# A change to a kernel

A Trainium2 kernel in raw Bass. Each change is traced through the code before it is run; then its result is given, and at the end why.

## The inputs

From the reference program:

~~~python
D_MODEL = 1024
BATCH = 1
SEQ = 1024
DEPTH = 1
DEC_BATCH = 8
DEC_SEQ = 8
PAST_LEN = 2048
PAGE_SIZE = 128
HEAD_DIM = 64
N_FOX_HEADS = 8
DIL_PATTERNS = ((128, 1), (512, 4), (2048, 16))
DIL_HEADS_PER_GROUP = 4
N_DIL_HEADS = DIL_HEADS_PER_GROUP * len(DIL_PATTERNS)
W_FOX = N_FOX_HEADS * HEAD_DIM
W_DIL = N_DIL_HEADS * HEAD_DIM
W_DIL_OUT = DIL_HEADS_PER_GROUP * HEAD_DIM
IN_SIZES = (W_FOX, W_FOX, W_FOX, N_FOX_HEADS, W_DIL, W_DIL, W_DIL, D_MODEL, D_MODEL)
D_IN = sum(IN_SIZES)
N_MEM = 256
N_XHEADS = 4
XHEAD_DIM = D_MODEL // N_XHEADS
D_FF = 2816
CONV_W = 3
ROPE_THETA = 10000.0
RMS_EPS = 1e-6
Q_BLOCK = 128
FGATE_BIAS_MEAN = 3.0
kernel_name = 'fox_dilated_gated_hybrid_step'
~~~

The reference program's inputs, by name, type and shape:

~~~text
x_prompt: float32 [1, 1024, 1024]
x_sample: float32 [8, 8, 1024]
mem_prompt: float32 [1, 256, 1024]
cache_fox_kv: float32 [160, 1, 128, 2, 8, 64]
cache_fox_logf: float32 [160, 1, 128, 8]
page_table: int32 [8, 16]
cache_win128_kv: float32 [1, 8, 128, 2, 4, 64]
cache_win512_kv: float32 [1, 8, 512, 2, 4, 64]
cache_win2048_kv: float32 [1, 8, 2048, 2, 4, 64]
cache_mem_kv: float32 [1, 8, 256, 2, 4, 256]
cache_ffn_conv: float32 [1, 8, 2, 5632]
g_mix: float32 [1, 1024]
w_in: float32 [1, 1024, 5896]
b_fgate: float32 [1, 8]
w_br_fox: float32 [1, 512, 1024]
w_br_dil: float32 [1, 256, 1024]
w_mix_out: float32 [1, 1024, 1024]
g_xattn: float32 [1, 1024]
g_mem: float32 [1, 1024]
w_xq: float32 [1, 1024, 1024]
w_xkv: float32 [1, 1024, 2048]
w_xo: float32 [1, 1024, 1024]
g_ffn: float32 [1, 1024]
w_up: float32 [1, 1024, 5632]
w_conv: float32 [1, 3, 5632]
b_conv: float32 [1, 5632]
w_down: float32 [1, 2816, 1024]
g_final: float32 [1024]
~~~

## The kernel

This version passes the check below. Parts that the changes do not touch are left out, as marked.

~~~python
from contextlib import ExitStack
import numpy as np
import concourse.bass as bass
from concourse import mybir
F32 = mybir.dt.float32
I32 = mybir.dt.int32
ALU = mybir.AluOpType
ACT = mybir.ActivationFunctionType
AX = mybir.AxisListType.X
P = 128
D = 1024
KD = D // P
S = 1024
NQ = S // P
NB, NS = 8, 8
# ... lines 16 to 19 left out
NPG = PAST // PAGE
# ... lines 21 to 110 left out
def build(nc, I, O, TAB):
    with ExitStack() as ctx:
        arena = ctx.enter_context(nc.sbuf_tensor("arena", [P, SBUF_COLS], F32))
# ... lines 114 to 135 left out
        def nth(stage, name, n):
            return stage["s"][name], stage["z"][name] + n
# ... lines 138 to 200 left out
        def norm(pfx, tiles, src, gname, dst, col0, xs, junk, load=None, ready=None, ring=3):
            s, z = again("norm", "squared rooted inverted scaled turned kept", lambda n: len(tiles))
# ... lines 203 to 227 left out
        def norm_dve(dve, n):
            s, z, c0, T, g = n["s"], n["z"], n["col0"], n["tiles"], n["g"]
            def keep(i):
# ... lines 231 to 237 left out
                last.then_inc(s["kept"], 1)
# ... lines 239 to 251 left out
        def norm_pe(pe, n):
            s, z = n["s"], n["z"]
            for i, (t, r) in enumerate(n["tiles"]):
                pe.wait_ge(s["scaled"], z["scaled"] + i + 1)
                if i >= 2:
                    pe.wait_ge(s["kept"], z["kept"] + i - 1)
# ... lines 258 to 291 left out
        def foxproj2_sp(sp):
            sp.wait_ge(fp["computed"], TT)
            sp.dma_start(wA, w_in[:, :, O_FQ:O_FQ + 512]).then_inc(fp["wv_in"], 16)
        def foxproj_pe(pe):
            pe.wait_ge(*nth(n1, "kept", TT))
# ... lines 297 to 638 left out
        for g in range(NG):
            totals = dict(vstored=16 * n_vstores(g), **{
                f"stored{x}": 16 * (stored_before(g, NQ + x) + (NB if x == NQ % 2 else 0)) for x in range(2)})
            s, z = again("dil", "computed rope_a rope_b rope_c roped v_copied turned kept stored0 "
# ... lines 643 to 684 left out
        def dil_turn(pe, g, t):
            s, z, r = dp[g]["s"], dp[g]["z"], rows_of(t)
            pe.wait_ge(s["roped"], z["roped"] + t + 1)
            if t >= 2:
                pe.wait_ge(s["kept"], z["kept"] + t - 1)
# ... lines 690 to 725 left out
        def dilproj_act(act, g):
# ... lines 727 to 730 left out
            for t in range(TT + 1):
# ... lines 732 to 740 left out
                if u < NQ:
                    v = bank.rearrange("p (j t) -> p j t", j=4)
                    act.activation(QTd[:, :, u * P:(u + 1) * P], v[:, 0:2, :], ACT.Copy, scale=QSCALE)
                    act.activation(KTd[:, :, u * P:(u + 1) * P], v[:, 2:4, :], ACT.Copy).then_inc(s["kept"], 1)
                else:
# ... lines 746 to 751 left out
                    last.then_inc(s["kept"], 1)
# ... lines 753 to 790 left out
        def dilatt_pe(pe, g):
            pe.wait_ge(*nth(dp[g], "kept", TT))
# ... lines 793 to 872 left out
        def paged(turns, groups, R, kts, s_sb, p_blocks, p_keep, pv, v_parts, o_ps, o_sb, o_blocks, stats, take_out, tail_at,
# ... lines 874 to 881 left out
            totals = dict(turned=NB * nt, kept_even=(NB * nt + 1) // 2, kept_odd=NB * nt // 2, scored=NB * len(gl),
                          drained=NB * nd, p_turned=NB * nps, p_kept=NB * nps, made=NB * made)
            s, z = again("pages", "turned kept_even kept_odd scored drained maxed expd p_turned p_kept inverted "
# ... lines 885 to 903 left out
            for b in range(NB):
                order = [x for k, bb, x in sched if k == "S" and bb == b]
# ... lines 906 to 914 left out
        def pages_pe(pe, a, k_ready, v_ready):
            s, z, R = a["s"], a["z"], a["R"]
            n_d = 0
            for what, b, i in a["sched"]:
# ... lines 919 to 926 left out
                elif what == "S":
# ... lines 928 to 934 left out
                    if g["first"]:
                        if n_d >= 2:
                            pe.wait_ge(s["drained"], z["drained"] + n_d - 1)
# ... lines 938 to 976 left out
        def turn_keep(eng, a, b, i, copy):
# ... lines 978 to 980 left out
            G = b * a["nkt"] + next(x for x, t in enumerate(sorted(need)) if t > i)
            if G >= 2:
                eng.wait_ge(*nth(a, "scored", a["scored_by"][G - 2]))
            t = a["turns"](b)[i]
            copy(t["dst"](a["kts"][G % 2]), t["src"](banks[n % 2])).then_inc(a["s"]["kept_odd" if n % 2 else "kept_even"], 1)
# ... lines 986 to 996 left out
        def pages_dve(dve, a, make=None):
            s, z, R = a["s"], a["z"], a["R"]
            n_d = 0
            for what, b, i in a["sched"]:
# ... lines 1001 to 1005 left out
                elif what == "S" and a["groups"](b, None)[i]["drain"] is not None:
# ... lines 1007 to 1011 left out
                    if add is None:
                        dve.tensor_copy(x[:, at:at + width], bank)
                        dve.tensor_reduce(a["GM"][0:R, b, k:k + 1], bank, AX, ALU.max).then_inc(s["drained"], 1)
                    else:
                        if a["add_ready"] is not None:
                            a["add_ready"](dve, b, i)
                        dve.tensor_tensor_reduce(x[:, at:at + width], bank, add, 1.0, NEG, ALU.add, ALU.max,
                                                 a["GM"][0:R, b, k:k + 1]).then_inc(s["drained"], 1)
                    n_d += 1
                elif what == "M":
                    dve.wait_ge(s["drained"], z["drained"] + (b + 1) * a["nd"])
# ... lines 1023 to 1033 left out
                    last.then_inc(s["p_kept"], 1)
                elif what == "V" and i == a["v_parts"] - 1:
                    dve.wait_ge(s["inverted"], z["inverted"] + b + 1)
                    dve.wait_ge(s["mixed"], z["mixed"] + b + 1)
                    if b:
                        dve.wait_ge(s["o_turned"], z["o_turned"] + b)
                    dve.tensor_scalar(a["o_sb"][0:R, :], a["o_ps"], a["L"][0:R, b:b + 1], None, ALU.mult).then_inc(s["scaled"], 1)
                elif what == "O":
                    dve.wait_ge(s["o_turned"], z["o_turned"] + b + 1)
                    for dst, src in a["take_out"](b, banks[5]):
                        last = dve.tensor_copy(dst, src)
                    last.then_inc(s["taken"], 1)
        def count_scores(a):
            a["scored_at"] = {x: n + 1 for n, x in enumerate((b, i) for k, b, i in a["sched"] if k == "S")}
            return a
        def pages_over(eng, a):
            eng.wait_ge(*nth(a, "taken", NB))
        def pair_out(oT, J):
            def out(b, bank):
                for a in range(2):
                    cols = bank[64 * a:64 * a + 64, 0:32 * J].rearrange("p (j x) -> p j x", x=32)
                    yield oT[64 * a:64 * a + 64, 0:J, S + b * NS:S + (b + 1) * NS], cols[:, :, NS * a:NS * a + NS]
            return out
        v_fox = take(2 * NPG * 512, f0).rearrange("p (b n c) -> p b n c", b=2, n=NPG)
        k_fox = take(3 * 512, f0 + 16384).rearrange("p (n c) -> p n c", n=3)
        kts_f = [take(2048, f0 + 17920 + 2048 * i).rearrange("p (j c) -> p j c", j=4) for i in range(2)]
        SF = PAST + P
        s_fox = [take(SF, f0 + 22016 + SF * i) for i in range(2)]
        bias_f = take(PAST, f0 + 26368).rearrange("p (g c) -> p g c", g=4)
        biasT = take(PAST, f0 + 28416)
        PT_f = take((NPG + 1) * 64, f0 + 30464).rearrange("p (n j c) -> p n j c", j=4, c=16)
        vn_f = take(512, f0 + 31552)
        tab_f = take(NB * SM + P, f0 + 32064)
        newadd = tab_f[:, 0:NB * SM].rearrange("p (b c) -> p b c", b=NB)
        pick_head = tab_f[0:HF, NB * SM:]
        ktn_f = take(4 * SM, f0 + 32704).rearrange("p (j c) -> p j c", j=4)
        o_fox = take(P, f0 + 32960)
        stats_f = take(NB * (2 + 5), f0 + 33088)
        biasN = take(SM, f0 + 33144)
        kn_f = take(512, f0 + 33208)
        lfs = take(NPG * SM, f0 + 22016).rearrange("p (n c) -> p n c", n=NPG)
        lf_all = take(NPG * SM, f0 + 33760).rearrange("p (n c) -> p n c", n=NPG)
        s_ptab = sem("page_table_loaded")
        s_lf = sem("past_log_forgets_loaded")
        fb = sems("foxbias", "suffix cleared summed kept new_kept new_in new_turned new_spread")
        s_bias = [sem(f"fox_bias_rows_spread{g}") for g in range(4)]
        fk_in = [sem(f"fox_k_page_in{i}") for i in range(3)]
        fv_in = [sem(f"fox_v_pages_in{i}") for i in range(2)]
        kv_pool = I["cache_fox_kv"].rearrange("n l s v h d -> n (l s) v (h d)")
        lf_pool = I["cache_fox_logf"].rearrange("n l s h -> n (l s) h")
        def lf_sp(sp):
            sp.dma_start(ptab[:, :], I["page_table"].rearrange("b n -> (b n)").unsqueeze(0)).then_inc(s_ptab, 16)
            sp.wait_ge(s_ptab, 16)
            for n in range(NB * NPG):
                pid = sp.value_load(ptab[0:1, n:n + 1], min_val=0, max_val=N_POOL - 1)
                b, p = n // NPG, n % NPG
                sp.dma_start(lf_all[:, p, b * HF:(b + 1) * HF],
                             lf_pool[bass.ds(pid, 1), :, :].rearrange("o s h -> (o s) h")).then_inc(s_lf, 16)
        def spread_bias(sp, b, G):
            for j in range(4):
                rows = biasT[b * HF + 2 * j:b * HF + 2 * j + 2, 512 * G:512 * (G + 1)]
                sp.dma_start(bias_f[32 * j:32 * j + 16, G, :],
                             rows.unsqueeze(1).to_broadcast([2, NS, 512])).then_inc(s_bias[G], 16)
        def foxpages_sp(sp):
            sp.wait_ge(cb["second"], 4)
            sp.wait_ge(*nth(dp[NG - 1], "vstored", 16 * n_vstores(NG - 1)))
            for x in range(2):
                sp.wait_ge(*nth(dp[NG - 1], f"stored{x}", 16 * (stored_before(NG - 1, NQ + x) + (NB if x == NQ % 2 else 0))))
            sp.wait_ge(s_foxout, FOXOUT)
            sp.wait_ge(fp["kstored0"], 16 * 5)
            sp.wait_ge(fp["kstored1"], 16 * 4)
            sp.dma_start(kn_f[0:SM, :], kv_new_s[:, 0, :]).then_inc(fb["new_in"], 16)
            sp.dma_start(tab_f, TAB["fox_sample"]).then_inc(fb["new_in"], 16)
            sp.dma_start(vn_f[0:SM, :], kv_new_s[:, 1, :]).then_inc(fb["new_in"], 16)
            for m in range(NB * NPG):
                b, p = m // NPG, m % NPG
                if m >= 3:
                    sp.wait_ge(*nth(pg_fox, "turned", m - 2))
                rows = pool_rows(sp, m)
                sp.dma_start(k_fox[:, m % 3, :], rows[:, 0, :]).then_inc(fk_in[m % 3], 16)
# ... lines 1114 to 1128 stand in the diff
        def fox_turns(b):
            return [dict(blocks=[k_fox[:, (b * NPG + p) % 3, j * P:(j + 1) * P] for j in range(4)],
                         dst=lambda kt, p=p: kt[:, :, (p % 4) * P:(p % 4 + 1) * P],
                         src=lambda bank: bank.rearrange("p (j c) -> p j c", j=4)) for p in range(NPG)]
        def fox_groups(b, kt):
            out = []
            for G in range(NPG // 4):
                mms = [] if kt is None else [(32 * j, 0, 512, qbF[:, j, b, :], kt[:, j, :], True, True) for j in range(4)]
                out.append(dict(turned=4 * (G + 1), first=True, mms=mms, drain=(G * 512, 512, bias_f[:, G, :])))
            out.append(dict(turned=None, first=True, drain=(PAST, SM, newadd[:, b, :]),
                            mms=[(32 * j, 0, SM, qbF[:, j, b, :], ktn_f[:, j, :], True, True) for j in range(4)]))
            return out
        def fox_pv(b):
            for p in range(NPG + 1):
                v = v_fox[:, b % 2, p, :] if p < NPG else vn_f
                yield [(banks[6][32 * j:32 * j + 16, 0:P], PT_f[:, p, j, :], v[:, j * P:(j + 1) * P], p == 0, p == NPG)
                       for j in range(4)]
        def fox_p_keep(i, bank):
            n = min(4, NPG + 1 - 4 * i)
            v = bank[:, 0:n * P].rearrange("p (n j c) -> p n j c", j=4, c=32)
            yield PT_f[:, 4 * i:4 * i + n, :, :], v[:, :, :, 0:16], None
        def fox_add_ready(eng, b, i):
            if i < 4:
                eng.wait_ge(s_bias[i], 64 * (b + 1))
        pg_fox = count_scores(paged(fox_turns, fox_groups, P, kts_f, s_fox, NPG + 1, fox_p_keep, fox_pv, 4, banks[6][:, 0:P],
                                    o_fox, 1, stats_f, pair_out(oTf, 4), 4, add_ready=fox_add_ready))
        def foxpages_pe(pe):
            pe.wait_ge(cb["second"], 4)
            pe.wait_ge(s_lf, 16 * NB * NPG)
            pe.wait_ge(fb["suffix"], NPG)
            for p in range(NPG):
                out = psum[0:SM, p * P:(p + 1) * P]
                pe.matmul(out, lf_all[:, p, :], cst["after"], start=True, stop=False)
                last = pe.matmul(out, lfs[:, p, :], ones, start=False, stop=True)
            pe.matmul(banks[4][0:HF, 0:SM], lfn[0:SM, NQ, :], cst["new_sum"][0:SM, :], start=True,
                      stop=True).then_inc(fb["summed"], 1)
            pe.wait_ge(fb["new_in"], 48)
            for j in range(4):
                last = pe.transpose(banks[5][:, j * SM:(j + 1) * SM], kn_f[0:SM, j * P:(j + 1) * P], ident[0:SM, 0:SM])
            last.then_inc(fb["new_turned"], 1)
            pe.wait_ge(fb["new_kept"], 1)
            pe.matmul(banks[7][:, 0:SM], pick_head, biasN[0:HF, :], start=True, stop=True).then_inc(fb["new_spread"], 1)
            pe.wait_ge(fb["kept"], 3)
            pages_pe(pe, pg_fox, lambda e, b, i: e.wait_ge(fk_in[(b * NPG + i) % 3], 16 * ((b * NPG + i) // 3 + 1)),
                     lambda e, b: e.wait_ge(fv_in[b % 2], 16 * NPG * (b // 2 + 1)))
        def foxpages_act(act):
            act.wait_ge(fb["summed"], 1)
            act.activation(biasT[0:SM, 1024:2048], psum[0:SM, 1024:2048], ACT.Copy).then_inc(fb["kept"], 1)
            pages_act(act, pg_fox)
        def foxpages_dve(dve):
            dve.wait_ge(s_lf, 16 * NB * NPG)
            dve.memset(lfs[:, NPG - 1, :], 0.0).then_inc(fb["suffix"], 1)
            for n, p in enumerate(range(NPG - 2, -1, -1)):
                dve.wait_ge(fb["suffix"], n + 1)
                dve.tensor_tensor(lfs[:, p, :], lfs[:, p + 1, :], lf_all[:, p + 1, :], ALU.add).then_inc(fb["suffix"], 1)
            dve.memset(bias_f, 0.0)
            dve.memset(vn_f[SM:P, :], 0.0)
            dve.wait_ge(fb["summed"], 1)
            dve.tensor_copy(biasN[0:HF, :], banks[4][0:HF, 0:SM]).then_inc(fb["new_kept"], 1)
            dve.tensor_copy(biasT[0:SM, 0:1024], psum[0:SM, 0:1024]).then_inc(fb["kept"], 1)
            for i in range(2):
                dve.memset(s_fox[i][:, PAST + SM:], 0.0)
            dve.wait_ge(fb["new_turned"], 1)
            dve.tensor_copy(ktn_f, banks[5][:, 0:4 * SM].rearrange("p (j c) -> p j c", j=4)).then_inc(fb["kept"], 1)
            dve.wait_ge(fb["new_in"], 48)
            dve.wait_ge(fb["new_spread"], 1)
            dve.tensor_tensor(newadd, newadd, banks[7][:, 0:SM].unsqueeze(1).to_broadcast([P, NB, SM]),
                              ALU.add).then_inc(fb["cleared"], 1)
            dve.wait_ge(fb["cleared"], 1)
            pages_dve(dve, pg_fox)
        DPG, RD = 13, 64
        kv_dil = take(2 * DPG * 512, f0).rearrange("p (b n v c) -> p b n v c", b=2, n=DPG, v=2)
        kts_d = [take(1024, f0 + 13312 + 1024 * i).rearrange("p (j c) -> p j c", j=2) for i in range(2)]
        s_dil = [take(512, f0 + 15360 + 512 * i) for i in range(2)]
        qz = [take(384, f0 + 16384 + 384 * i).rearrange("p (j n c) -> p j n c", j=2, c=16) for i in range(2)]
        PT_own = take(64, f0 + 17152).rearrange("p (x j c) -> p x j c", x=2, j=2)
        PT_mask = take(384, f0 + 17216).rearrange("p (n j c) -> p n j c", j=2, c=16)
        vn_d = take(NB * 256, f0 + 17600).rearrange("p (b c) -> p b c", b=NB)
        kn_d = take(NG * 256, f0 + 19648).rearrange("p (g c) -> p g c", g=NG)
        ktn_d = take(NG * 2 * SM, f0 + 20416).rearrange("p (g j c) -> p g j c", g=NG, j=2)
# ... lines 1209 to 1214 left out
        dn2 = sems("winnew", "in cleared turned kept")
        W0 = (0, 1, 5, 13)
        def dilpages_sp(sp):
            for b in range(NB):
                if b < 2:
                    sp.wait_ge(*nth(pg_fox, "mixed", NB - 1 + b))
# ... lines 1221 to 1227 left out
                if b == 0:
                    pages_over(sp, pg_fox)
                    sp.dma_start(tab_d, TAB["win_sample"]).then_inc(dn2["in"], 16)
                    sp.wait_ge(dn2["cleared"], 1)
                    for g, (w, _) in enumerate(WINS):
                        new = O[f"win{w}_s"][0, :, w - NS:w].rearrange("b s v h d -> b s v (h d)")
                        for bb in range(NB):
                            sp.dma_start(kn_d[bb * NS:(bb + 1) * NS, g, :], new[bb, :, 0, :]).then_inc(dn2["in"], 16)
# ... lines 1236 to 1284 left out
        def dilpages_pe(pe):
            pages_over(pe, pg_fox)
# ... lines 1287 to 1292 left out
            pe.wait_ge(dn2["kept"], 1)
            pages_pe(pe, pg_dil, lambda e, b, i: e.wait_ge(dk_in[b % 2], 16 * NG * (b // 2 + 1)),
                     lambda e, b: e.wait_ge(dv_in[b % 2], 16 * NG * (b // 2 + 1)))
        def dilpages_act(act):
            pages_over(act, pg_fox)
            pages_act(act, pg_dil)
        def dilpages_dve(dve):
            pages_over(dve, pg_fox)
# ... lines 1301 to 1305 left out
            dve.tensor_copy(ktn_d.rearrange("p g j c -> p (g j c)"), banks[5][:, 0:NG * 2 * SM]).then_inc(dn2["kept"], 1)
# ... lines 1307 to 1319 left out
        def gates_sp(sp):
            for q in range(4):
                if q == 0:
                    pages_over(sp, pg_fox)
# ... lines 1324 to 1425 left out
        cx = sems("cross", "computed copied turned kept w_in0 w_in1 kvstored")
# ... lines 1427 to 1442 left out
        def cross_pe(pe):
            norm_pe(pe, n2)
            pe.wait_ge(*nth(n2, "kept", TT))
            norm_pe(pe, nm_)
            pe.wait_ge(*nth(nm_, "kept", 2))
# ... lines 1448 to 1457 left out
            for v in range(4):
                t, h = v // 2, v % 2
                pe.wait_ge(cx["copied"], 4)
                if v >= 2:
                    pe.wait_ge(cx["kept"], v - 1)
# ... lines 1463 to 1491 left out
        def cross_dve(dve):
# ... lines 1493 to 1495 left out
            for v in range(4):
                t, h = v // 2, v % 2
                dve.wait_ge(cx["turned"], v + 1)
                dve.tensor_copy(KTm[:, 4 * h:4 * h + 4, t * P:(t + 1) * P],
                                banks[6 + v % 2].rearrange("p (j t) -> p j t", j=4)).then_inc(cx["kept"], 1)
# ... lines 1501 to 1520 left out
        def crossatt(eng, run):
            eng.wait_ge(cx["copied"], 32)
            eng.wait_ge(cx["computed"], 32)
            eng.wait_ge(cx["kept"], 4)
# ... lines 1525 to 1615 left out
        def mlp_pe(pe):
            norm_pe(pe, n3)
            pe.wait_ge(*nth(n3, "kept", TT))
# ... lines 1619 to 1637 left out
        def mlp_act(act):
            norm_act(act, n3)
            act.wait_ge(*nth(n3, "scaled", TT))
            act.wait_ge(*nth(n3, "kept", TT))
# ... lines 1642 to 1698 left out
        cv = sems("convout", "turned kept stored0 stored1")
        def convout_pe(pe, q):
# ... lines 1701 to 1704 left out
            else:
                pe.wait_ge(cv["kept"], q)
# ... lines 1707 to 1709 left out
        def convout_act(act):
            act.wait_ge(mp["computed"], NU2)
            for q in range(4):
# ... lines 1713 to 1715 left out
                act.activation(cvo[q % 2][0:18, :], psum[0:18, 2048:2048 + 11 * P], ACT.Copy).then_inc(cv["kept"], 1)
        def convout_pool(pool):
            for q in range(4):
                pool.wait_ge(cv["kept"], q + 1)
# ... lines 1720 to 1729 left out
        ln = dict(s=ln_s, z=ln_z)
        s_out = sem("y_ready")
        s_y = sem("y_stored")
        def down_sp(sp):
            sp.wait_ge(mp["computed"], NU2)
            sp.dma_start(wd[0], w_dn[:, :, 0:256]).then_inc(dn_["w_in0"], 16)
            sp.wait_ge(mp["tap2"], 2 * NU2)
            sp.wait_ge(mp["tailed"], 2 * NU2)
            sp.wait_ge(mp["gated"], NU2)
            sp.dma_start(wd[1], w_dn[:, :, 256:512]).then_inc(dn_["w_in1"], 16)
            sp.dma_start(gfin, I["g_final"].unsqueeze(0).partition_broadcast(P).rearrange("p o h -> p (o h)")).then_inc(dn_["g_in"], 16)
            for q in (2, 3):
                sp.wait_ge(dn_["computed"], TT * (q - 1))
                sp.dma_start(wd[q % 2], w_dn[:, :, 256 * q:256 * q + 256]).then_inc(dn_[f"w_in{q % 2}"], 16)
        def down_pe(pe):
            pe.wait_ge(mp["gated"], NU2)
            for u in range(4 * TT):
                q, t = u // TT, u % TT
                r = rows_of(t)
                if t == 0:
                    pe.wait_ge(dn_[f"w_in{q % 2}"], 16 * (q // 2 + 1))
                if u >= 2:
                    pe.wait_ge(dn_["added"], u - 1)
                for f in range(NF):
                    last = pe.matmul(banks[u % 2][0:r, 0:256], hT[:, f, t * P:t * P + r], wd[q % 2][:, f, :],
                                     start=(f == 0), stop=(f == NF - 1))
                last.then_inc(dn_["computed"], 1)
                if u in (1, 3):
                    convout_pe(pe, 2 + u // 2)
        LC = 3 * TT + 2
        def down_act(act):
            act.wait_ge(dn_["computed"], 3 * TT)
            for t in range(TT):
                r = rows_of(t)
                act.wait_ge(dn_["added"], 3 * TT + t + 1)
                act.activation(sq[0:r, :], x_res[0:r, t, :], ACT.Square,
                               accum_out=ssq[0:r, LC + t:LC + t + 1]).then_inc(ln["s"]["squared"], 1)
                act.wait_ge(*nth(ln, "squared", t + 1))
                act.activation(std[0:r, LC + t:LC + t + 1], ssq[0:r, LC + t:LC + t + 1], ACT.Sqrt,
                               bias=eps_t[0:r, :], scale=1.0 / D).then_inc(ln["s"]["rooted"], 1)
        def down_dve(dve):
            dve.wait_ge(dn_["g_in"], 16)
            for u in range(4 * TT):
                q, t = u // TT, u % TT
                r = rows_of(t)
                dve.wait_ge(dn_["computed"], u + 1)
                xr = x_res[0:r, t, 256 * q:256 * q + 256]
                dve.tensor_tensor(xr, xr, banks[u % 2][0:r, 0:256], ALU.add).then_inc(dn_["added"], 1)
                if q == 3 and t >= 1:
                    last_norm(dve, t - 1)
            last_norm(dve, NQ)
        def last_norm(dve, t):
            r = rows_of(t)
            dve.wait_ge(*nth(ln, "rooted", t + 1))
            dve.reciprocal(rstd[0:r, LC + t:LC + t + 1], std[0:r, LC + t:LC + t + 1]).then_inc(ln["s"]["inverted"], 1)
            dve.wait_ge(*nth(ln, "inverted", t + 1))
            dve.scalar_tensor_tensor(out=x_res[0:r, t, :], in0=x_res[0:r, t, :], scalar=rstd[0:r, LC + t:LC + t + 1],
                                     in1=gfin[0:r, :], op0=ALU.mult, op1=ALU.mult).then_inc(s_out, 1)
        def down_pool(pool):
            for t in range(TT):
                pool.wait_ge(s_out, t + 1)
                dst = O["y_p"][0, t * P:(t + 1) * P, :] if t < NQ else O["y_s"].rearrange("b s d -> (b s) d")
                pool.dma_start(dst, x_res[0:rows_of(t), t, :]).then_inc(s_y, 16)
            pool.wait_ge(s_y, 16 * TT)
            pool.wait_ge(s_shift, 16 * SHIFTS)
            pool.wait_ge(s_foxout, FOXOUT)
            pool.wait_ge(fp["kstored0"], 16 * 5)
            pool.wait_ge(fp["kstored1"], 16 * 4)
            for g in range(NG):
                pool.wait_ge(*nth(dp[g], "vstored", 16 * n_vstores(g)))
                for x in range(2):
                    n = stored_before(g, NQ + x) + (NB if x == NQ % 2 else 0)
                    if n:
                        pool.wait_ge(*nth(dp[g], f"stored{x}", 16 * n))
            pool.wait_ge(cx["kvstored"], 32)
            pool.wait_ge(cv["stored0"], 64)
            pool.wait_ge(cv["stored1"], 64)
        block = ctx.enter_context(nc.Block())
        @block.sync
        def _(sp):
# ... lines 1810 to 1817 stand in the diff
            dilpages_sp(sp)
            gates_sp(sp)
            mix_sp(sp)
            cross_sp(sp)
            xpages_sp(sp)
            mlp_sp(sp)
            down_sp(sp)
        @block.gpsimd
        def _(pool):
            prep_pool(pool)
            foxproj_pool(pool)
# ... lines 1829 to 1834 stand in the diff
        @block.scalar
        def _(act):
            prep_act(act)
            act.wait_ge(s_clear, 3)
            norm_act(act, n1)
            foxproj_act(act)
            foxatt_act(act)
            for g in range(NG):
                dilproj_act(act, g)
                dilatt_other(act, g, att_act)
            combine_act(act)
            act.wait_ge(cb["second"], 4)
            foxpages_act(act)
            dilpages_act(act)
            gates_act(act)
            cross_act(act)
            crossatt(act, att_act)
            xpages_act(act)
            mlp_act(act)
            convout_act(act)
            down_act(act)
        @block.vector
        def _(dve):
            prep_dve(dve)
            norm_dve(dve, n1)
            foxproj_dve(dve)
            foxatt_dve(dve)
            for g in range(NG):
                dilproj_dve(dve, g)
                dilatt_other(dve, g, att_dve)
            combine_dve(dve)
            foxpages_dve(dve)
            dilpages_dve(dve)
            gates_dve(dve)
            mix_dve(dve)
            cross_dve(dve)
            crossatt(dve, att_dve)
            xpages_dve(dve)
            crossout_dve(dve)
            mlp_dve(dve)
            down_dve(dve)
        @block.tensor
        def _(pe):
            prep_pe(pe)
            norm_pe(pe, n1)
            foxproj_pe(pe)
            foxatt_pe(pe)
            for g in range(NG):
                dilproj_pe(pe, g)
                dilatt_pe(pe, g)
            combine_pe(pe)
            foxpages_pe(pe)
            dilpages_pe(pe)
            gates_pe(pe)
            mix_pe(pe)
            cross_pe(pe)
            crossatt(pe, att_pe)
            xpages_pe(pe)
            crossout_pe(pe)
            mlp_pe(pe)
            convout_pe(pe, 0)
            convout_pe(pe, 1)
            down_pe(pe)
IN_NAMES = ["x_prompt", "x_sample", "mem_prompt", "cache_fox_kv", "cache_fox_logf", "page_table",
            "cache_win128_kv", "cache_win512_kv", "cache_win2048_kv", "cache_mem_kv", "cache_ffn_conv",
            "g_mix", "w_in", "b_fgate", "w_br_fox", "w_br_dil", "w_mix_out", "g_xattn", "g_mem", "w_xq", "w_xkv",
            "w_xo", "g_ffn", "w_up", "w_conv", "b_conv", "w_down", "g_final"]
OUTS = [("y_p", (1, S, D)), ("y_s", (NB, NS, D)),
        ("fox_kv_p", (1, 1, S, 2, HF, DH)), ("fox_lf_p", (1, 1, S, HF)),
        ("fox_kv_s", (1, NB, NS, 2, HF, DH)), ("fox_lf_s", (1, NB, NS, HF)),
        ("win128_p", (1, 1, 128, 2, HD, DH)), ("win512_p", (1, 1, 512, 2, HD, DH)),
        ("win2048_p", (1, 1, 1024, 2, HD, DH)),
        ("win128_s", (1, NB, 128, 2, HD, DH)), ("win512_s", (1, NB, 512, 2, HD, DH)),
        ("win2048_s", (1, NB, 2048, 2, HD, DH)),
        ("mem_kv_p", (1, 1, NMEM, 2, HX, DX)), ("conv_p", (1, 1, 2, 2 * FF)), ("conv_s", (1, NB, 2, 2 * FF))]
def kernel(**inputs):
    import concourse.bacc as bacc
    from concourse.bass_utils import run_bass_kernel_spmd
    nc = bacc.Bacc("TRN2", target_bir_lowering=False, num_devices=1)
    arrays, ins, outs, tabs = {}, {}, {}, {}
# ... lines 1915 to 1924 left out
    for name, shape in OUTS:
# ... lines 1926 to 1929 left out
~~~

## The check

Each version is built for the chip and then run in the instruction-level simulator with its race detector on. The run must end, and the outputs must be finite and agree with the reference within bounds. A version can fail by a data race, a semaphore race, a deadlock, NaN or inf, wrong values, a read of memory that it has not written, or a refusal by the build. The simulator fills memory that was never written with NaN and refuses most reads of bytes that still belong to an earlier tile. The race detector takes semaphore waits and drains, with what follows from them, as order. Queue order serves between TensorE's matmuls and transposes, except in the row-tile case below; on another engine it does not order a compute instruction's write after an earlier compute instruction's read, whatever the distance. It also counts as data races, when nothing orders them, two engines on one PSUM bank and 32-partition quadrant, reads included; two matmuls from different row tiles of one tiling mode into one bank and quadrant; and two Pool instructions in which different Q7 cores both read or both write the same 16 partitions, the cores being counted from each operand's start partition. A wait on an engine's compute instruction covers its earlier compute instructions. Most reads of SBUF or PSUM bytes last written under another tensor's name are refused, padding included.

## Change 1, to the kernel above

~~~diff
--- before.py
+++ after.py
@@ -1114,15 +1114,14 @@
                 if b >= 2 and p == 0:
                     sp.wait_ge(*nth(pg_fox, "mixed", b - 1))
                 sp.dma_start(v_fox[:, b % 2, p, :], rows[:, 1, :]).then_inc(fv_in[b % 2], 16)
-                if m == 2:
-                    sp.wait_ge(fb["kept"], 3)
-                    for G in range(4):
-                        spread_bias(sp, 0, G)
-                if m >= 10 and (m - 10) % 4 == 0:
-                    bb, G = (m - 10) // 16 + 1, (m - 10) // 4 % 4
-                    if bb < NB:
-                        sp.wait_ge(*nth(pg_fox, "drained", (bb - 1) * 5 + 2 + G))
-                        spread_bias(sp, bb, G)
+        def foxpages_pool(pool):
+            pool.wait_ge(fb["kept"], 3)
+            for b in range(NB):
+                for G in range(4):
+                    if b:
+                        pool.wait_ge(*nth(pg_fox, "drained", (b - 1) * 5 + 2 + G))
+                        pool.wait_ge(s_bias[G], 64 * b)
+                    spread_bias(pool, b, G)
         def pool_rows(sp, m):
             pid = sp.value_load(ptab[0:1, m:m + 1], min_val=0, max_val=N_POOL - 1)
             return kv_pool[bass.ds(pid, 1), :, :, :].rearrange("o s v c -> (o s) v c")
@@ -1810,8 +1809,8 @@
             prep_sp(sp)
             norm_sp(sp, n1)
             foxproj_sp(sp)
+            foxproj2_sp(sp)
             lf_sp(sp)
-            foxproj2_sp(sp)
             for g in range(NG):
                 dilproj_sp(sp, g)
             foxpages_sp(sp)
@@ -1829,6 +1828,7 @@
             shift_pool(pool)
             for g in range(NG):
                 dil_pool(pool, g)
+            foxpages_pool(pool)
             cross_pool(pool)
             convout_pool(pool)
             down_pool(pool)
~~~

### Trace

1. The diff, hunk by hunk.
- Hunk 1 (foxpages_sp): deletes the wait on `fb["kept"]` at m == 2, the `drained` waits at m = 10, 14, …, and the `spread_bias` calls on SP. The new `foxpages_pool` waits for `fb["kept"]` 3, then for 8 batches × 4 groups waits (only if b > 0) on `drained` and `s_bias[G]` and issues the same four DMAs from the Pool queue. Buffers: biasT (read), bias_f (written).
- Hunk 2 (sync block): `foxproj2_sp` now goes before `lf_sp`. Buffers: wA, ptab, lf_all; semaphores `fp["wv_in"]`, s_ptab, s_lf.
- Hunk 3 (gpsimd block): `foxpages_pool(pool)` comes after the `dil_pool` calls and before `cross_pool`.

2. Names and binding. `foxpages_pool` uses fb, pg_fox, s_bias, nth, NB and spread_bias. pg_fox is assigned further down, but the function is called only inside the block, after that assignment. `spread_bias(sp, b, G)` takes its engine as a parameter, so passing pool binds. `pool_rows` stays defined and is still used by foxpages_sp.

3. Is the DMA legal from Pool? The source is `rows.unsqueeze(1).to_broadcast([2, NS, 512])`, from SBUF biasT; the destination is 16 partitions of bias_f, also SBUF. Neither side is PSUM, both are F32, and there is no transpose. The Trainium skill's DMA page allows plain copies from GpSimd, allows a source to repeat, and ties only transpose to the hardware-generated path. Each destination element is named once. Each DMA moves 16 rows of 2 KiB, so descriptor volume is small. Source dims 2×8×512 and destination 16×512 hold 8192 elements each. The shapes are those SP used; how the builder balances them for Pool is not printed.

4. First trip, b = 0. `pool.wait_ge(fb["kept"], 3)`: the increments are one by ACT (biasT columns 1024:2048) and two by DVE (biasT columns 0:1024, then ktn_f). Three increments exist in all, so 3 means all of them. The biasT halves are then written. `dve.memset(bias_f, 0.0)` sits earlier on DVE than both of its kept increments, and a wait on an engine's compute instruction covers its earlier compute instructions, so the memset is ordered before the DMA writes.

5. Does Pool lack the waits that SP had made for older tenants of this space (`vstored`, `stored0/1`, `s_foxout`, `kstored`)? The third kept increment follows DVE's wait on `new_turned`. PE raises that after `pe.wait_ge(fb["new_in"], 48)`, and the three `new_in` DMAs are issued by SP only after all those waits. So kept 3 carries them to Pool.

6. Middle trip, b = 3, G = 1. Pool waits `drained` ≥ 2·5 + 3 = 13. The DVE drains batch 2 as counts 11 to 15, with group 1 as count 12, if score groups run 0 to 4; the building of the schedule is left out. The read of bias_f[:, 1, :] is `dve.tensor_tensor_reduce(...)` with `.then_inc(s["drained"], 1)`, so count 13 covers it plus one. SP waited for the same count, `(bb - 1) * 5 + 2 + G`. Then `s_bias[1]` ≥ 192: batches 0 to 2 gave 4·16 each, 192. The next four DMAs raise it to 256, which is what DVE wants: `64 * (b + 1)` with b = 3.

7. Last trip, b = 7, G = 3: drained ≥ 6·5 + 5 = 35, the new-key drain of batch 6, which needs no bias. s_bias[3] goes from 448 to 512, matching DVE's 64·8.

8. Semaphore race on s_bias? Two in-flight sets sharing a semaphore would let a wait pass early. Here each set for one G begins only after `pool.wait_ge(s_bias[G], 64 * b)`, so earlier sets have landed in full; within a set DVE waits for the whole 64. The four G values have separate semaphores, and SP no longer touches them.

9. Deadlock? DVE at batch b, group G waits for s_bias[G], which needs Pool, which needs only drains of batch b − 1 and its own earlier DMAs. Drain (b−1, 4) uses newadd, and `fox_add_ready` skips i = 4. No edge returns to a later batch. Pool reaches the function after dil_pool, and foxpages_sp already needs those stores. cross_pool is now held until the last bias set is issued; its lines are left out, while the printed cross functions of PE and DVE come after the fox pages.

10. What else did SP's deleted waits order? k_fox loads from m = 3 keep `turned` ≥ m − 2, and PE reaches pages_pe only past `pe.wait_ge(fb["kept"], 3)`. v_fox loads for b ≥ 2 keep `mixed` ≥ b − 1. Before the first such wait, v_fox spans f0 to f0+16384 and k_fox runs to f0+17920, clear of lfs at f0+22016 and of bias_f at f0+26368. SP running ahead is therefore bounded by the same slot releases.

11. Later reuse of bias_f and biasT. Is there a stage that assumed SP program order behind its own bias DMAs? The printed dilpages stages of PE, ACT and DVE and gates_sp start with `pages_over` (taken 8); dilpages_sp waits for it after its b = 0 loads. DVE's `taken` follows all its drains, each of which followed its s_bias wait, so all 32 sets have landed. The dilpages loads before that wait go to kv_dil, f0 to f0+13312, guarded by `mixed` 7 and 8; that is v_fox space only.

12. Hunk 2. foxproj2_sp waits for `fp["computed"]` TT and then loads wA; it needs neither ptab nor lf_all. The lf_sp loads now start later. Can the later lf_all write hit something? lf_all must survive until foxpages in either order, and earlier users before the old place remain earlier. Does foxproj need s_lf? Its printed waits do not; s_lf appears in foxpages_pe and foxpages_dve, both downstream. The count 16·128 is unchanged, s_ptab is still awaited before the value loads, and dilproj_sp still follows both.

13. Weighing. The riskiest new access is the Pool DMA overwriting bias_f[:, G, :] for the next batch while DVE may read the old one; `pool.wait_ge(*nth(pg_fox, "drained", (b - 1) * 5 + 2 + G))` closes it, and the s_bias wait keeps the counts unambiguous. Remaining doubt lies in unseen Pool functions and the broadcast form on the software queue. The forecast is that the version passes.

Verdict before the run: it passes the check (chance of passing: 88 in 100).

### Result

The version passed the check. It also gave the right result on a Trainium2 chip.

## Why change 1 passed

A near version failed with a data race:

~~~text
RaceCondition: Single-core race (core 0)
READ(arena) without proper synchronization with prior op WRITE(arena) that updates fox_bias_rows_spread0 to 80, but this READ only waited on fox_bias_rows_spread0 >= 64. The prior op is SDMA packets on SWDGE queue 0 (qPoolDynamic) engines 0,1 (#150 on engine 0).
Prior Instruction I-4979 :  PL DMACopy wait:S[fox_bias_rows_spread0]>=64 out=[dt.float32@arena_set+44584:[[53000, 16], [1, 1], [1, 512]]] in=[dt.float32@arena_set+470632:[[53000, 2], [0, 8], [1, 512]]] queue=qPoolDynamic mode=Copy oob_is_err=True cce_op=AluOpType.bypass single_packet=False ant_dge_precooked=False  update:S[fox_bias_rows_spread0]+=16
[cut]
~~~

From that version to this one:

~~~diff
--- before.py
+++ after.py
@@ -1120,5 +1120,5 @@
                 for G in range(4):
                     if b:
-                        pool.wait_ge(*nth(pg_fox, "drained", (b - 1) * 5 + 1 + G))
+                        pool.wait_ge(*nth(pg_fox, "drained", (b - 1) * 5 + 2 + G))
                         pool.wait_ge(s_bias[G], 64 * b)
                     spread_bias(pool, b, G)
~~~

The place most easily broken is Pool's overwrite of `bias_f[:, G, :]` for batch b while DVE may still read batch b − 1's rows. The line that holds it is `pool.wait_ge(*nth(pg_fox, "drained", (b - 1) * 5 + 2 + G))`, the count SP used before.

The near version had `+ 1 + G`. Its message names a Pool copy that takes `fox_bias_rows_spread0` to 80, which is the first DMA of b = 1, G = 0. The source offset agrees: 470632 − 44584 = 8·53000 + 2048, so row 8 of `biasT`, 2048 columns after `bias_f`. The read "only waited on" 64, which fits DVE's drain of batch 0, group 0 (`s_bias[i], 64 * (b + 1)`); the part of the message shown here does not print the reader.

There, `drained` ≥ 1 did not cover that read. So the first drain is not group 0. Likely it is the new-key group, whose `turned=None` needs no page; the lines that build the schedule are left out. Group G is then drain G + 2 of its batch, and `+ 2 + G` covers it exactly.

The rule, from the message and the check: a wait orders an overwrite only if its count covers the reading instruction, which the count of a later compute instruction of the same engine does too. `pool.wait_ge(s_bias[G], 64 * b)` also keeps successive sets apart on one semaphore, though the covered drain had itself waited for that value, and SP's code had no such wait; dropping it was not run.

The trace in hindsight. The forecast was right. Step 6 decided it, with step 13 naming the right line, but on a guessed drain order, since the schedule is left out.

Step 6 is false at "count 13 covers it plus one": the near run shows group 0 is not drained first, so with one earlier drain group 1 of batch 2 is count 13 itself, with no spare. Step 7's "the new-key drain of batch 6" is likely false for the same reason: 35 would be group 3. Step 11's "guarded by mixed 7 and 8" is false for loads before `pages_over`: only the b = 0 wait, 7, precedes it.

The pass settles the doubts over the broadcast form on Pool's queue and the left-out Pool functions for this run.

To carry over. When refills of a shared slot move to another engine, check that the wait count covers the read itself in the order the reader really drains, not in group-index order.
